# A change to a kernel

A Trainium2 kernel in raw Bass. Each change is traced through the code before it is run; then its result is given, and at the end why.

## The inputs

From the reference program:

~~~python
D_MODEL = 1024
BATCH = 1
SEQ = 512
DEPTH = 1
RET_HEADS = 4
RET_DK = 64
RET_DV = 128
RET_CHUNK = 128
DSA_HEADS = 8
DSA_KV_HEADS = 2
DSA_HD = 64
IDX_HEADS = 8
IDX_HD = 64
TOPK_MAX = 256
Q_BLOCK = 128
N_EXPERTS = 32
TOP_K = 4
D_EXPERT = D_MODEL
SWIGLU_LIMIT = 7.0
SWIGLU_ALPHA = 1.702
MOE_BLOCK = 128
EPS = 1e-6
RET_W = RET_HEADS * RET_DV
DSA_W = DSA_HEADS * DSA_HD
MIX_W = RET_W + DSA_W
IN_SPLITS = (RET_HEADS * RET_DK,
             RET_HEADS * RET_DK,
             RET_W,
             RET_W,
             DSA_HEADS * DSA_HD,
             DSA_KV_HEADS * DSA_HD,
             DSA_KV_HEADS * DSA_HD,
             IDX_HEADS * IDX_HD,
             IDX_HD,
             IDX_HEADS)
IN_COLS = sum(IN_SPLITS)
kernel_name = 'hybrid_retention_dsa_moe_layer'
_drawn_inputs = setup_inputs
def setup_inputs(seed: int = 0) -> dict:
    key = jax.random.key(seed)
    ks = jax.random.split(key, 16)
    f32 = jnp.float32
    def nrm(k, shape, scale):
        return jax.random.normal(k, shape, f32) * scale
    return {
        'x': nrm(ks[0], (BATCH, SEQ, D_MODEL), 1.0),
        'c': nrm(ks[1], (BATCH, D_MODEL), 1.0),
        'ada_w': nrm(ks[2], (DEPTH, D_MODEL, 6 * D_MODEL), 0.5 * D_MODEL ** -0.5),
        'ada_b': nrm(ks[3], (DEPTH, 6 * D_MODEL), 0.02),
        'norm1_g': 1.0 + nrm(ks[4], (DEPTH, D_MODEL), 0.02),
        'w_in': nrm(ks[5], (DEPTH, D_MODEL, IN_COLS), D_MODEL ** -0.5),
        'mix_scale': 1.0 + nrm(ks[6], (DEPTH, MIX_W), 0.02),
        'w_o': nrm(ks[7], (DEPTH, MIX_W, D_MODEL), MIX_W ** -0.5),
        'norm2_g': 1.0 + nrm(ks[8], (DEPTH, D_MODEL), 0.02),
        'router_w': nrm(ks[9], (DEPTH, D_MODEL, N_EXPERTS), D_MODEL ** -0.5),
        'router_b': nrm(ks[10], (DEPTH, N_EXPERTS), 0.01),
        'w_gu': nrm(ks[11], (DEPTH, N_EXPERTS, D_MODEL, 2 * D_EXPERT), D_MODEL ** -0.5),
        'b_gu': nrm(ks[12], (DEPTH, N_EXPERTS, 2 * D_EXPERT), 0.01),
        'w_down': nrm(ks[13], (DEPTH, N_EXPERTS, D_EXPERT, D_MODEL), D_EXPERT ** -0.5),
        'b_down': nrm(ks[14], (DEPTH, N_EXPERTS, D_MODEL), 0.01),
        'final_g': 1.0 + nrm(ks[15], (D_MODEL,), 0.02),
    }
def setup_inputs(seed=0):
    import zlib
    import numpy as np
    out = dict(_drawn_inputs(seed))
    spreads = {}
    factors = {'norm1_g': 3.105,
     'mix_scale': 6.937,
     'norm2_g': 11.527,
     'router_b': 21.462,
     'b_gu': 43.538,
     'b_down': 180.167,
     'final_g': 22.802}
    for name, (base, spread) in spreads.items():
        noise = np.random.default_rng([zlib.crc32(name.encode()), seed]).standard_normal(out[name].shape)
        drawn = base * np.exp(spread * noise) if base else spread * noise
        out[name] = __import__('jax').numpy.asarray(drawn.astype(out[name].dtype))
    for name, factor in factors.items():
        out[name] = (out[name] * factor).astype(out[name].dtype)
    return out
~~~

## The kernel

This version passes the check below. Parts that the changes do not touch are left out, as marked.

~~~python
import math
from contextlib import ExitStack
import numpy as np
import concourse.bass as bass
from concourse import mybir
ALU = mybir.AluOpType
ACT = mybir.ActivationFunctionType
AX = mybir.AxisListType
F32 = mybir.dt.float32
F32R = mybir.dt.float32r
BF16 = mybir.dt.bfloat16
I32 = mybir.dt.int32
U32 = mybir.dt.uint32
P = 128
D = 1024
S = 512
T = S // P
KD = D // P
EPS = 1e-6
RH, RDV = 4, 128
AH, AG, HD = 8, 2, 64
# ... lines 22 to 24 left out
K = 4
# ... lines 26 to 33 left out
LOG_G = [math.log1p(-2.0 ** (-5 - h)) for h in range(RH)]
SLOPE = [2.0 ** (-8.0 * (h + 1) / AH) for h in range(AH)]
# ... lines 36 to 43 left out
PARTS = 4
HALF = SLOT // 2
AHEAD = 4
# ... lines 47 to 54 left out
A_AV = A_AK + 1
A_AQ = A_AV + 1
A_VT = A_AQ + 1
# ... lines 58 to 77 stand in the diff
          w_gu, b_gu, w_down, b_down, final_g, out):
    x = x.rearrange("b s d -> (b s) d")
    out = out.rearrange("b s d -> (b s) d")
    ada_w, w_in, w_o, router_w = ada_w[0], w_in[0], w_o[0], router_w[0]
    w_gu, b_gu, w_down, b_down = w_gu[0], b_gu[0], w_down[0], b_down[0]
    xn2_dram = nc.dram_tensor("xn2_rows", (S, D), F32, kind="Internal").ap()
    g_dram = nc.dram_tensor("g_rows", (2, D), F32, kind="Internal").ap()
    y_dram = nc.dram_tensor("expert_rows", (S * K, D), F32, kind="Internal").ap()
    ctx = ExitStack()
    with ctx:
        def sb(name, shape, dt=F32):
            return ctx.enter_context(nc.sbuf_tensor(name, shape, dt))
        def sem(name):
            return ctx.enter_context(nc.semaphore(name))
        banks = ctx.enter_context(nc.psum_tensor("bank", [P, 4096], F32))
        bank = [banks[:, 512 * i:512 * i + 512] for i in range(8)]
# ... lines 94 to 97 left out
        area_at = nc.sbuf_base - 4 * AREA
        def view(at, *dims):
            n = int(np.prod(dims))
            assert at + n <= AREA, (at, dims)
            v = area[:, at:at + n]
            if len(dims) == 2:
                v = v.rearrange("p (a b) -> p a b", a=dims[0])
            if len(dims) == 3:
                v = v.rearrange("p (a b c) -> p a b c", a=dims[0], b=dims[1])
# ... lines 107 to 113 stand in the diff
        rv = view(5120, T, 512)
        rgs = view(7168, T, 512)
        av = view(9216, T, 128)
        iw = view(9728, T, IH)
        iwT = view(16672, S)[0:IH, :]
        avT = view(7168, S)
        xn = view(3072, T, D)
        h_whole = [view(0 if k < 4 else 7168, 4, S)[:, k % 4, :] for k in range(KD)]
        acc = view(9760, 4096)
# ... lines 123 to 131 stand in the diff
        score = view(16672, 1152)
        SC_AT = [None, 0, 256, 640]
        work = view(17824, 512)
        decay = view(15136, RH, S)
# ... lines 136 to 155 left out
        ident = sb("ident", [P, P])
# ... lines 157 to 160 left out
        after = dist[:, P:2 * P]
# ... lines 162 to 166 left out
        epsc = sb("epsc", [P, 1])
        vecT = sb("vecT", [P, 72])
# ... lines 169 to 173 left out
        a1 = sb("a1", [P, KD])
        a2 = sb("a2", [P, KD])
        ss = sb("ss", [P, 16])
# ... lines 177 to 185 stand in the diff
        idxf = sb("idxf", [P, T * K])
        dgate = sb("dgate", [P, T, K])
# ... lines 188 to 196 left out
        gidx = sb("gidx", [P, 1], U32)
        sidx = sb("sidx", [P, 1], U32)
        with ExitStack() as projecting:
            w_hi = projecting.enter_context(nc.sbuf_tensor("w_hi", [P, AHEAD, HALF], F32R))
            w_lo = projecting.enter_context(nc.sbuf_tensor("w_lo", [P, AHEAD, HALF], F32R))
        e_hi = sb("e_hi", [P, PARTS, SLOT], F32R)
        e_lo_at = [nc.sbuf_base, nc.sbuf_base + 4 * SLOT, area_at, area_at + 4 * SLOT]
        e_lo = [nc.alloc_sbuf_tensor_at(f"e_lo{n}", [P, SLOT], F32R, offset=at) for n, at in enumerate(e_lo_at)]
        act_hi = nc.alloc_sbuf_tensor_at("act_hi", [P, KD, P], F32R, offset=area_at + 4 * 5632)
        act_lo = nc.alloc_sbuf_tensor_at("act_lo", [P, KD, P], F32R, offset=area_at + 4 * 6656)
# ... lines 207 to 212 stand in the diff
            ro = hT[:, 0:4, :].rearrange("p t (h e) -> p t h e", h=RH)
        x_hi = sb("x_hi", [P, KD, P], F32R)
# ... lines 215 to 235 left out
        act_full, act_taken = sem("act_full"), sem("act_taken")
        dve_full, dve_taken = sem("dve_full"), sem("dve_taken")
# ... lines 238 to 245 left out
        decay_raw, decay_ready = sem("decay_raw"), sem("decay_ready")
        g_bias_in, g_stored = sem("g_bias_in"), sem("g_stored")
# ... lines 248 to 255 stand in the diff
        places_ready, places_used = sem("places_ready"), sem("places_used")
        table_in, table_full = sem("table_in"), sem("table_full")
# ... lines 258 to 268 left out
        prod_ready, y_ready = sem("prod_ready"), sem("y_ready")
# ... lines 270 to 289 left out
        QUERY = [A_AQ] + [A_VT + 1 + m for m in range(3)]
# ... lines 291 to 300 left out
        def abank(j):
            return bank[j % 3]
        def hbank(k):
            return bank[1 + k % 7]
        def dbank(j):
            return bank[3] if j == D_RG + T - 1 else bank[4 + j % 3]
        class Opening:
            def __init__(self, i):
                self.i, self.n0 = i, CHUNKS * i
            def at(self, c):
# ... lines 311 to 316 left out
        class Later:
            def __init__(self, i):
                self.i = i
            def at(self, c):
# ... lines 321 to 326 left out
        def rows_of(t):
            rows = ring[:, t * K * D:(t + 1) * K * D] if t < T - 1 else ring_more[:]
# ... lines 329 to 333 left out
        def _(sp):
# ... lines 335 to 341 left out
            def load(n, dst, src):
                sp.dma_start(dst, src).then_inc(landed[n % SLOTS], 16)
# ... lines 344 to 346 left out
            WIN_COLS = [None, 2304, 2560, 2048, None, None, 0, 256, 1024, 1280, 512, 768]
            def slot_free(n):
# ... lines 349 to 351 left out
                elif which == "B":
                    k, half = divmod(LOAD_B.index(n), 2)
# ... lines 354 to 356 left out
            def w_in_load(i, n):
# ... lines 358 to 361 left out
                    load(n, d[:, :, 128:136], win[:, :, 2880:2888])
                elif i in (4, 5):
# ... lines 364 to 370 stand in the diff
                                q.then_inc(landed[n % SLOTS], 16)
                            else:
                                q.then_inc(query_in[i - 4], 16)
                else:
                    at = WIN_COLS[i]
                    load(n, wcols(n), win[:, :, at:at + 256])
            for n, which in enumerate(SEQUENCE):
# ... lines 378 to 384 left out
                elif which == "B":
                    k, half = divmod(LOAD_B.index(n), 2)
# ... lines 387 to 393 left out
            def down_chunk(period, c, q, e):
                s = period.raw_slot(c)
                src = w_down[e, 2 * q * P:(2 * q + 2) * P, :].rearrange("(p k) n -> p k n", k=2)
                sp.dma_start(raw(s).rearrange("p (k n) -> p k n", k=2), src).then_inc(raw_in[s], 16)
            def raw_free(period, c):
                sp.wait_ge(lo_ready, period.at(c) - (SLOTS - 1))
            def opening(i, e):
                period = Opening(i)
                for c in range(GU):
# ... lines 403 to 408 left out
                    elif c == 5:
                        sp.wait_ge(dve_full, D_["o31"] + 1)
# ... lines 411 to 450 left out
        def _(pool):
            steps = [0]
            def done(ins):
                steps[0] += 1
                ins.then_inc(pool_step, 1)
                pool.wait_ge(pool_step, steps[0])
            done(nc.gpsimd.memset(ones[:], 1.0))
            done(nc.gpsimd.memset(epsc[:], EPS))
            done(nc.gpsimd.memset(future[:], 0.0))
            done(nc.gpsimd.affine_select(out=ident[:], in_=ones[:], compare_op=ALU.is_equal, fill=0.0, base=0,
# ... lines 461 to 463 left out
            done(nc.gpsimd.iota(dist[:], pattern=[[1, S]], base=-384, channel_multiplier=-1,
# ... lines 465 to 467 left out
            for b in range(4):
                done(nc.gpsimd.iota(eid[32 * b:32 * b + 32, :], pattern=[[0, 1]], base=0, channel_multiplier=1,
# ... lines 470 to 475 stand in the diff
                pool.wait_ge(rest_scaled, i + 1)
                if k > 0:
                    pool.wait_ge(rest_used[half], k)
                nc.gpsimd.tensor_tensor(o, slot(LOAD_B[n]), o, ALU.add).then_inc(rest_used[half], 1)
# ... lines 480 to 483 left out
            pool.wait_ge(dve_taken, D_RG + T)
            nc.gpsimd.iota(decay[:, RH - 1, :], pattern=[[1, S]], base=0, channel_multiplier=-1,
                           allow_small_or_imprecise_dtypes=True).then_inc(decay_raw, 1)
            for h in range(RH):
# ... lines 488 to 499 left out
            pool.wait_ge(dve_taken, D_GROW + 4)
            pool.dma_start(g_dram.rearrange("(o a) d -> o (a d)", o=1), g_vals).then_inc(g_stored, 16)
# ... lines 502 to 508 stand in the diff
                pool.dma_start(b_raw[32 * j:32 * j + 32, 0:2048], b_gu).then_inc(bias_in, 16)
                pool.dma_start(b_raw[32 * j:32 * j + 32, 2048:3072], b_down).then_inc(bias_in, 16)
# ... lines 511 to 518 left out
            last_token, last_row = pool.to_reg(S - 1), pool.to_reg(S * K - 1)
# ... lines 520 to 523 left out
            def choose_bias(sel, at, ready):
                pool.tensor_copy(sel[:], hot96[:, at].broadcast_to((96, P))).then_inc(ready, 1)
# ... lines 526 to 543 left out
            def store(i, before, now):
                pool.wait_ge(d_bias_used, i)
                choose_bias(sel_d, now, sel_d_ready)
                pool.wait_ge(y_ready, i + 1)
# ... lines 548 to 583 left out
        def _(a):
            steps = [0]
            def done(ins):
                steps[0] += 1
                ins.then_inc(act_step, 1)
                a.wait_ge(act_step, steps[0])
            def copy(dst, src, scale=1.0):
                return nc.scalar.activation(dst, src, ACT.Copy, scale=scale)
            def affine(dst, src, scale, bias):
                return nc.scalar.activation(dst, src, ACT.Identity, scale=scale, bias=bias)
            a.wait_ge(small_in, 16 * 5)
            nc.scalar.activation(csig[:], cs[:], ACT.Sigmoid).then_inc(csig_ready, 1)
            for t in range(T):
# ... lines 597 to 603 stand in the diff
                copy(xn[:, t, :], xs[:, t, :], ri[:, t:t + 1]).then_inc(xn_ready, 1)
            j = A_VEC
            a.wait_ge(act_full, j + 1)
            copy(vecT[:], abank(j)[:, 0:72]).then_inc(act_taken, 1)
            def rest_scale(low, high):
                for n in B_POOL:
                    k, r = n // 2, LOAD_B[n]
                    if low < r < high:
                        a.wait_ge(landed[r % SLOTS], 16 * (r // SLOTS + 1))
                        copy(slot(r), slot(r), sc_c[:, k:k + 1]).then_inc(rest_scaled, 1)
            def w_hi_part(h):
# ... lines 615 to 625 left out
                copy(split_half(w_hi, h), w_half(h)).then_inc(w_hi_ready, 1)
# ... lines 627 to 629 left out
            for k in range(KD):
                j = A_HT + k
                a.wait_ge(act_full, j + 1)
                if k < H_DVE:
                    affine(h_hi[:, k, :], hbank(k)[:], a1[:, k:k + 1], modA[:, k:k + 1]).then_inc(act_taken, 1)
                else:
                    affine(h_whole[k], hbank(k)[:], a1[:, k:k + 1], modA[:, k:k + 1]).then_inc(act_taken, 1)
                    a.wait_ge(act_taken, j + 1)
                    copy(h_hi[:, k, :], h_whole[k]).then_inc(h_hi_ready, 1)
            for h in range(2, AHEAD):
                w_hi_part(h)
            def take(j, dst, scale=1.0, src=None):
                a.wait_ge(act_full, j + 1)
                copy(dst, abank(j)[:] if src is None else src, scale).then_inc(act_taken, 1)
            take(A_IK, ikT)
            w_hi_part(4)
            take(A_IW, iwT, 1.0, abank(A_IW)[0:IH, :])
            w_hi_part(5)
            for m in range(4):
                take(A_IQ + m, iqT[:, m, :])
                w_hi_part(6 + m)
            take(A_IT, iw, W_IDX, abank(A_IT)[:, 0:T * IH].rearrange("p (t h) -> p t h", t=T))
            for n in range(3 * IH):
                t = 1 + n // IH
                a.wait_ge(act_full, A_SC + n + 1)
                if n >= 3:
                    a.wait_ge(rel_added, n - 2)
                nc.scalar.activation(rel[:, n % 3, 0:(t + 1) * P], abank(A_SC + n)[:, 0:(t + 1) * P],
                                     ACT.Relu).then_inc(act_taken, 1)
            take(A_AK, akT)
            w_hi_part(10)
# ... lines 661 to 667 stand in the diff
            for m in range(2):
                take(A_RQ + m, rqT[:, m, :])
                w_hi_part(16 + m)
            for m in range(2):
                take(A_RK + m, rkT[:, m, :], HD ** -0.5)
# ... lines 673 to 676 left out
            def sigmoid_rg(t):
                a.wait_ge(dve_full, D_RG + t + 1)
                if t >= 2:
                    a.wait_ge(dve_taken, D_RG + t - 1)
                nc.scalar.activation(rel[:, t % 2, :], dbank(D_RG + t)[:], ACT.Sigmoid).then_inc(rgsig_ready, 1)
# ... lines 682 to 684 left out
            for c in range(2):
                for t in range(T):
                    take(A_RV + c * T + t, rv[:, t, 256 * c:256 * c + 256], 1.0, abank(A_RV + c * T + t)[:, 0:256])
# ... lines 688 to 690 left out
            for h in range(RH):
                nc.scalar.activation(decay[:, h, :], decay[:, RH - 1, :], ACT.Exp,
                                     scale=LOG_G[h]).then_inc(decay_raw, 1)
            for h in range(RH):
                b = bank[3 + 4 * (h % 2)]
                a.wait_ge(ro_full, h + 1)
                for n in range(T):
# ... lines 698 to 730 stand in the diff
                nc.scalar.activation(rt[:, t:t + 1], ss[:, t:t + 1], ACT.Sqrt, scale=1.0 / D,
                                     bias=epsc[:]).then_inc(rms_root, 1)
                a.wait_ge(rms_inv, 2 + t)
                copy(xn2[:, t, :], xs[:, t, :], ri[:, t:t + 1]).then_inc(xn2_ready, 1)
            def h2(t):
                for half in range(2):
                    j = A_H2 + 2 * t + half
                    a.wait_ge(act_full, j + 1)
                    for q in range(4):
                        k = 4 * half + q
                        last = affine(hT[:, k, t * P:(t + 1) * P], abank(j)[:, q * P:(q + 1) * P], a2[:, k:k + 1],
                                      modB[:, k:k + 1])
                    last.then_inc(act_taken, 1)
# ... lines 744 to 751 left out
            def hi(period, c):
                a.wait_ge(*period.landed(c))
                if period.i is not first or c >= PARTS:
                    a.wait_ge(chunk_used, period.at(c) - (PARTS - 1))
                copy(e_hi[:, c % PARTS, :], raw(period.raw_slot(c))).then_inc(hi_ready, 1)
            def x_parts(i):
                for half in range(2):
# ... lines 759 to 765 left out
                    copy(x_hi[:, 4 * half:4 * half + 4, :], xgT[:, 4 * half:4 * half + 4, :]).then_inc(xhi_ready, 1)
# ... lines 767 to 771 left out
            def sigmoid(i):
                a.wait_ge(gate_ready, i + 1)
                nc.scalar.activation(sg, gc, ACT.Sigmoid, scale=ALPHA).then_inc(sig_ready, 1)
            def rows_out():
                copy(ys, banks[:, 2048:3072]).then_inc(y_ready, 1)
# ... lines 777 to 825 left out
            for t in range(T):
                a.wait_ge(x3_ready, 2 * t + 2)
                done(nc.scalar.activation(rows_of(t)[:, 1, :], xs[:, t, :], ACT.Square, accum_out=ss[:, t:t + 1]))
                nc.scalar.activation(rt[:, t:t + 1], ss[:, t:t + 1], ACT.Sqrt, scale=1.0 / D,
                                     bias=epsc[:]).then_inc(last_root, 1)
        @block.tensor
        def _(pe):
            def free(j):
                if j >= 3:
                    pe.wait_ge(act_taken, j - 2)
            def dfree(j):
                if j >= 3 and j != D_RG + T - 1:
                    pe.wait_ge(dve_taken, j - 2)
# ... lines 839 to 880 left out
            for n in range(3 * IH):
                t, h = 1 + n // IH, n % IH
                j = A_SC + n
                lo = HD * (h % 2)
                free(j)
                pe.matmul(abank(j)[:, 0:(t + 1) * P], iqT[lo:lo + HD, h // 2, t * P:(t + 1) * P],
                          ikT[lo:lo + HD, 0:(t + 1) * P], start=True, stop=True).then_inc(act_full, 1)
# ... lines 888 to 891 left out
            pe.wait_ge(act_taken, A_AV + 1)
            for t in range(T):
                mm = pe.transpose(abank(A_VT)[:, t * P:(t + 1) * P], avT[:, t * P:(t + 1) * P], ident[:])
            mm.then_inc(act_full, 1)
# ... lines 896 to 901 left out
            def by_token(o, h, t):
                pair, rows = slice(h % AHEAD, h % AHEAD + 2), slice(t * P, (t + 1) * P)
# ... lines 904 to 908 left out
            for c in range(2):
                pe.wait_ge(w_lo_ready, 16 + 2 * c + 2)
                for t in range(T):
                    mm = by_token(dbank(D_RG + t)[:, 256 * c:256 * c + 256], 16 + 2 * c, t)
                    if c == 1:
                        mm.then_inc(dve_full, 1)
                if c == 0:
                    mm.then_inc(rg_half, 1)
            for c in range(2):
                pe.wait_ge(w_lo_ready, 20 + 2 * c + 2)
                for t in range(T):
                    j = A_RV + c * T + t
                    free(j)
                    by_token(abank(j)[:, 0:256], 20 + 2 * c, t).then_inc(act_full, 1)
# ... lines 923 to 928 left out
            for n, at in enumerate((0, 512, 3072, 3584)):
                j = D_GROW + n
                dfree(j)
                pe.matmul(dbank(j)[0:1, :], ones[:, 0:1], acc[:, at:at + 512], start=True,
                          stop=True).then_inc(dve_full, 1)
            pe.wait_ge(act_taken, A_RV + 2 * T)
            for h in range(RH):
                lo = HD * (h % 2)
                for m in range(T):
                    j = D_RS + h * T + m
                    dfree(j)
                    pe.matmul(dbank(j)[:, 0:RS_W[m]], rkT[lo:lo + HD, h // 2, m * P:(m + 1) * P],
                              rqT[lo:lo + HD, h // 2, m * P:S], start=True, stop=True).then_inc(dve_full, 1)
                b = bank[3 + 4 * (h % 2)]
                if h >= 2:
                    pe.wait_ge(ro_taken, h - 1)
                elif h == 1:
                    pe.wait_ge(affine_ready, 2)
                pe.wait_ge(dve_taken, D_RS + h * T + T)
                for n in range(T):
                    for m in range(n + 1):
                        at = RS_AT[m] + (n - m) * P
# ... lines 951 to 1002 stand in the diff
                for k in range(KD):
                    n = LOAD_O[k // 2]
# ... lines 1005 to 1007 left out
                    mm = pe.matmul(dbank(j)[:], hT[:, k, t * P:(t + 1) * P], w[:, k % 2, q * 512:(q + 1) * 512],
# ... lines 1009 to 1011 left out
                mm.then_inc(dve_full, 1)
            def turn_rows(t):
                pe.wait_ge(xn2_ready, t + 1)
                for half in range(2):
                    j = A_H2 + 2 * t + half
                    free(j)
                    for q in range(4):
                        at = (4 * half + q) * P
                        mm = pe.transpose(abank(j)[:, q * P:(q + 1) * P], xn2[:, t, at:at + P], ident[:])
                    mm.then_inc(act_full, 1)
            def router_logits(t):
                pe.wait_ge(act_taken, A_H2 + 2 * t + 2)
# ... lines 1024 to 1030 left out
                mm.then_inc(dve_full, 1)
            def counts(t):
# ... lines 1033 to 1038 left out
                mm.then_inc(dve_full, 1)
# ... lines 1040 to 1071 left out
            pe.transpose(bank[1][:, 0:P], tabT, ident[:]).then_inc(table_full, 1)
# ... lines 1073 to 1091 left out
            def gate_up(period):
# ... lines 1093 to 1100 left out
                for c in range(GU):
                    pe.wait_ge(lo_ready, period.at(c) + 1)
                    for b in range(4):
                        cols = slice(b * 512, b * 512 + 512)
                        hi, lo = e_hi[:, c % PARTS, cols], e_lo[c % PARTS][:, cols]
# ... lines 1106 to 1109 left out
            def down(period, c0):
# ... lines 1111 to 1118 left out
                for n in range(DN):
                    c = c0 + n
                    pe.wait_ge(lo_ready, period.at(c) + 1)
                    for k in range(2):
                        kk = 2 * n + k
                        for q in range(2):
                            cols = slice(k * D + q * 512, k * D + q * 512 + 512)
                            hi, lo = e_hi[:, c % PARTS, cols], e_lo[c % PARTS][:, cols]
# ... lines 1127 to 1182 left out
        def _(v):
            steps = [0]
            def done(ins):
                steps[0] += 1
                ins.then_inc(dve_step, 1)
                v.wait_ge(dve_step, steps[0])
            tt, ts, stt = nc.vector.tensor_tensor, nc.vector.tensor_scalar, nc.vector.scalar_tensor_tensor
# ... lines 1190 to 1223 left out
            for k in range(KD):
                if k < H_DVE:
                    v.wait_ge(act_taken, A_HT + k + 1)
                    ts(h_whole[k], hbank(k)[:], a1[:, k:k + 1], modA[:, k:k + 1], ALU.mult,
                       ALU.add).then_inc(h_copied, 1)
# ... lines 1229 to 1231 left out
                tt(h_lo[:, k, :], h_whole[k], h_hi[:, k, :].bitcast(F32), ALU.subtract).then_inc(h_lo_ready, 1)
            for h in range(2, 10):
                w_lo_part(h)
            for n in range(3 * IH):
# ... lines 1236 to 1238 left out
                v.wait_ge(act_taken, A_SC + n + 1)
                stt(out=o, in0=rel[:, n % 3, 0:w], scalar=iw[:, t, h:h + 1],
                    in1=future[:, S - w:S] if h == 0 else o, op0=ALU.mult, op1=ALU.add).then_inc(rel_added, 1)
                v.wait_ge(rel_added, n + 1)
            def lo(period, c):
                v.wait_ge(hi_ready, period.at(c) + 1)
                tt(e_lo[c % PARTS][:], raw(period.raw_slot(c)), e_hi[:, c % PARTS, :].bitcast(F32),
                   ALU.subtract).then_inc(lo_ready, 1)
            def x_rest(i):
                for half in range(2):
                    v.wait_ge(xhi_ready, i * 2 + (half + 1))
                    at = slice(4 * half, 4 * half + 4)
                    tt(x_lo[:, at, :], xgT[:, at, :], x_hi[:, at, :].bitcast(F32), ALU.subtract).then_inc(xlo_ready, 1)
            def act_rest(i):
                for half in range(2):
                    v.wait_ge(ahi_ready, i * 2 + (half - 1))
                    at = slice(4 * half, 4 * half + 4)
                    tt(act_lo[:, at, :], bank[6 + half].rearrange("p (k n) -> p k n", k=4),
                       act_hi[:, at, :].bitcast(F32), ALU.subtract).then_inc(alo_ready, 1)
# ... lines 1258 to 1272 left out
            for t in range(T):
                v.wait_ge(rgsig_ready, t + 1)
                tt(rgs[:, t, :], dbank(D_RG + t)[:], rel[:, t % 2, :], ALU.mult).then_inc(dve_taken, 1)
            v.wait_ge(mod_full, 2)
            done(tt(modB[:], bank[7][:, 0:16], vecT[:, 24:40], ALU.add))
            stt(out=a2[:], in0=modB[:, 8:16], scalar=1.0, in1=vecT[:, 56:64], op0=ALU.add,
                op1=ALU.mult).then_inc(affine_ready, 1)
            v.wait_ge(g_bias_in, 32)
            for n in range(4):
                j = D_GROW + n
                v.wait_ge(dve_full, j + 1)
                tt(g_vals[:, n * 512:(n + 1) * 512], dbank(j)[0:1, :], g_bias[:, n * 512:(n + 1) * 512],
                   ALU.add).then_inc(dve_taken, 1)
            v.wait_ge(decay_ready, RH)
            for h in range(RH):
                if h >= 2:
                    v.wait_ge(ro_full, h - 1)
                for m in range(T):
                    j = D_RS + h * T + m
# ... lines 1292 to 1327 stand in the diff
                o = xs[:, t, q * 512:(q + 1) * 512]
                v.wait_ge(dve_full, j + 1)
                tt(tmp, dbank(j)[:], g_row[:, q * 512:(q + 1) * 512], ALU.mult).then_inc(dve_taken, 1)
                v.wait_ge(dve_taken, j + 1)
                tt(o, o, tmp, ALU.add).then_inc(x2_ready, 1)
                v.wait_ge(x2_ready, 2 * t + q + 1)
            def inverse(t):
                v.wait_ge(rms_root, 2 + t)
                nc.vector.reciprocal(ri[:, t:t + 1], rt[:, t:t + 1]).then_inc(rms_inv, 1)
            def choose(t):
                j = D_[f"l{t}"]
                v.wait_ge(dve_full, j + 1)
                tt(lgt[:, t, :], dbank(j)[:, 0:E], rb[:], ALU.add).then_inc(dve_taken, 1)
                v.wait_ge(dve_taken, j + 1)
# ... lines 1342 to 1347 left out
                nc.vector.tensor_reduce(hot32[:, t, :], o.rearrange("p k e -> p e k"), AX.X,
                                        ALU.add).then_inc(hot_ready, 1)
            def place(t):
                c4 = slice(t * K, (t + 1) * K)
                j = D_[f"c{t}"]
                v.wait_ge(dve_full, j + 1)
                tt(hotC, hot[:, c4, :], dbank(j)[:, 0:E].unsqueeze(1).broadcast_to((P, K, E)),
                   ALU.mult).then_inc(dve_taken, 1)
                v.wait_ge(dve_taken, j + 1)
# ... lines 1357 to 1367 left out
                at = (t % 2) * K
# ... lines 1369 to 1526 left out
~~~

## The check

Each version is built for the chip and then run in the instruction-level simulator with its race detector on. The run must end, and the outputs must be finite and agree with the reference within bounds. A version can fail by a data race, a semaphore race, a deadlock, NaN or inf, wrong values, a read of memory that it has not written, or a refusal by the build. The simulator fills memory that was never written with NaN and refuses most reads of bytes that still belong to an earlier tile.

## Change 1, to the kernel above

~~~diff
--- before.py
+++ after.py
@@ -58,20 +58,21 @@
 A_RQ = A_VT + 4
 A_RK = A_RQ + 2
 A_RV = A_RK + 2
-A_PT = A_RV + 2 * T
-A_MIX = A_PT + T * AH
-A_H2 = A_MIX + KD
+A_MIX = A_RV + 2 * T
+A_H2 = A_MIX + RH
 D_RG = 0
 D_GROW = D_RG + T
 D_RS = D_GROW + 4
-D_QK = D_RS + T * RH
-D_WO = D_QK + T * AH
+D_WO = D_RS + T * RH
 AFTER_MIX = [f"o{t}{q}" for t in range(T - 1) for q in range(2)] + ["l0", "o30", "c0", "l1", "o31"]
 AFTER_MIX += ["c1", "l2", "l3", "c2", "c3"]
 D_ = {name: D_WO + n for n, name in enumerate(AFTER_MIX)}
 W_HALVES = 24
 B_POOL = [n for n in range(2 * KD) if n % 2 or n >= 12]
-RET_FROM = 12
+PAIRS = [(q, 4 + (q ^ 1)) for q in range(4)]
+STEPS = 4 * T
+TURN_LAG, VALUE_LAG = 3, 5
+RET_FROM = 5
 SPLIT_EVERY = 3
 H_DVE = 5
 def build(nc, x, c, ada_w, ada_b, norm1_g, w_in, mix_scale, w_o, norm2_g, router_w, router_b,
@@ -107,7 +108,6 @@
             return v
         iqT = view(0, 4, S)
         rqT, rkT = view(0, 2, S), view(1024, 2, S)
-        att = view(0, T, 512)
         ikT = view(2048, S)
         akT = view(2560, S)
         aqT = view(3072, 4, S)
@@ -123,9 +123,7 @@
         RS_W = [S - P * m for m in range(T)]
         RS_AT = [sum(RS_W[:m]) for m in range(T)]
         rs = view(9760, 2, sum(RS_W))
-        lg = view(9760, 3, S)
-        pr = view(9760 + 1536, 3, S)
-        prT = view(15136, 3, S)
+        pr = view(9760, 4, 2, S)
         NEG_AT = [0, 128, 384, 768]
         neg = view(13856, 1280)
         rel = view(15136, 3, S)
@@ -177,9 +175,10 @@
         rt = sb("rt", [P, 16])
         ri = sb("ri", [P, 16])
         mx8 = sb("mx8", [P, 8])
-        nmax = sb("nmax", [P, 4])
-        psum_ = sb("psum_", [P, AH, T])
-        pinv = sb("pinv", [P, AH, T])
+        nmax = sb("nmax", [P, 4, 2])
+        psum_ = sb("psum_", [P, 4, 2])
+        pinv = sb("pinv", [P, 4, 2])
+        q_scale = sb("q_scale", [P, 4])
         rb = sb("rb", [P, E])
         top8 = sb("top8", [P, T, 8])
         idx8 = sb("idx8", [P, T, 8], U32)
@@ -207,6 +206,8 @@
         with ExitStack() as first:
             h_lo = first.enter_context(nc.sbuf_tensor("h_lo", [P, KD, S], F32R))
             h_hi = first.enter_context(nc.sbuf_tensor("h_hi", [P, KD, S], F32R))
+        prT_at = nc.sbuf_base
+        prT = nc.alloc_sbuf_tensor_at("prT", [P, 4, T, S], F32, offset=prT_at)
         ring_more = sb("ring_more", [P, 2 * SLOT])
         with ExitStack() as second:
             hT = second.enter_context(nc.sbuf_tensor("hT", [P, KD, S], F32))
@@ -248,8 +249,11 @@
         g1_in = sem("g1_in")
         ro_full, ro_taken, ro_summed, ret_ready = (sem("ro_full"), sem("ro_taken"), sem("ro_summed"),
                                                    sem("ret_ready"))
-        nmax_ready, prob_ready, pv_full, pv_taken = (sem("nmax_ready"), sem("prob_ready"),
-                                                     sem("pv_full"), sem("pv_taken"))
+        scales_ready = sem("scales_ready")
+        logits_full, logits_taken, prob_ready = sem("logits_full"), sem("logits_taken"), sem("prob_ready")
+        inv_ready, norm_ready, turned_full = sem("inv_ready"), sem("norm_ready"), sem("turned_full")
+        turned_even, turned_odd = sem("turned_even"), sem("turned_odd")
+        values_full, values_taken = sem("values_full"), sem("values_taken")
         x2_ready, xn2_ready, xn2_stored = sem("x2_ready"), sem("xn2_ready"), sem("xn2_stored")
         router_in = sem("router_in")
         hot_ready = sem("hot_ready")
@@ -364,7 +368,7 @@
                     d = wcols(n)
                     for a in range(2):
                         for b in range(2):
-                            at = 1536 + (4 * b + 2 * (i - 4) + a) * HD
+                            at = 1536 + PAIRS[2 * (i - 4) + a][b] * HD
                             q = sp.dma_start(d[:, :, (2 * a + b) * HD:(2 * a + b + 1) * HD],
                                              win[:, :, at:at + HD])
                             if (a, b) == (1, 1):
@@ -470,6 +474,11 @@
                                     allow_small_or_imprecise_dtypes=True))
             nc.gpsimd.memset(flag[0:32, :], 0.0).then_inc(consts_ready, 1)
             done(nc.gpsimd.memset(acc[:, 2048:4096], 0.0))
+            for m, pair in enumerate(PAIRS):
+                for b, h in enumerate(pair):
+                    nc.gpsimd.memset(q_scale[HD * b:HD * b + HD, m:m + 1],
+                                     HD ** -0.5 / SLOPE[h]).then_inc(scales_ready, 1)
+                    pool.wait_ge(scales_ready, 2 * m + b + 1)
             for i, n in enumerate(B_POOL):
                 k, half = n // 2, n % 2
                 o = acc[:, 2048 * half:2048 * half + 2048]
@@ -502,7 +511,8 @@
             pool.wait_ge(g_stored, 16)
             pool.wait_ge(ro_taken, RH)
             pool.dma_start(g_row, g_dram[0].partition_broadcast(P)).then_inc(g1_in, 16)
-            pool.wait_ge(act_taken, A_MIX + KD)
+            pool.wait_ge(act_taken, A_MIX + RH)
+            pool.wait_ge(values_taken, 4)
             pool.dma_start(rw, router_w.rearrange("(k p) e -> p k e", p=P)).then_inc(router_in, 16)
             pool.dma_start(rb[:], router_b[0].partition_broadcast(P)).then_inc(router_in, 16)
             for j in range(3):
@@ -597,7 +607,7 @@
                 a.wait_ge(x_in[t], 16)
                 done(nc.scalar.activation(xn[:, t, :], xs[:, t, :], ACT.Square, accum_out=ss[:, t:t + 1]))
             a.wait_ge(consts_ready, 1)
-            copy(nmax[:, 0:1], ident[:, 0:1]).then_inc(y_ready, 1)
+            copy(nmax[:, 0, 0:1], ident[:, 0:1]).then_inc(y_ready, 1)
             nc.scalar.activation(rt[:, 0:T], ss[:, 0:T], ACT.Sqrt, scale=1.0 / D, bias=epsc[:]).then_inc(rms_root, 1)
             a.wait_ge(rms_inv, 1)
             for t in range(T):
@@ -661,7 +671,9 @@
             take(A_AV, avT)
             w_hi_part(11)
             for m in range(4):
-                take(QUERY[m], aqT[:, m, :], HD ** -0.5)
+                if m == 0:
+                    a.wait_ge(scales_ready, AH)
+                take(QUERY[m], aqT[:, m, :], q_scale[:, m:m + 1])
                 w_hi_part(12 + m)
                 if m == 0:
                     take(A_VT, av, 1.0, abank(A_VT)[:].rearrange("p (t n) -> p t n", t=T))
@@ -698,33 +710,39 @@
                     done(nc.scalar.activation(sq[:, 0:P], b[:, n * P:(n + 1) * P], ACT.Square,
                                               accum_out=ss[:, n * RH + h:n * RH + h + 1]))
                 copy(ro[:, :, h, :], b[:].rearrange("p (t e) -> p t e", t=T)).then_inc(ro_taken, 1)
-            order = [(t, h) for t in range(T) for h in range(AH)]
-            def probs(n):
-                t, h = order[n]
-                w = (t + 1) * P
-                a.wait_ge(nmax_ready, n + 1)
-                if n >= 3:
-                    a.wait_ge(act_full, A_PT + n - 3 + 1)
-                nc.scalar.activation(pr[:, n % 3, 0:w], lg[:, n % 3, 0:w], ACT.Exp, bias=nmax[:, n % 4:n % 4 + 1],
-                                     accum_out=psum_[:, h, t:t + 1]).then_inc(prob_ready, 1)
-            def turned(n):
-                w = (order[n][0] + 1) * P
-                j = A_PT + n
-                a.wait_ge(act_full, j + 1)
-                if n >= 3:
-                    a.wait_ge(pv_full, n - 2)
-                copy(prT[:, n % 3, 0:w], abank(j)[:, 0:w]).then_inc(act_taken, 1)
-            for n in range(len(order) + 1):
-                if n == RET_FROM - 4:
+            def probs(i):
+                w = (i % T + 1) * P
+                for b in range(2):
+                    a.wait_ge(logits_taken, 2 * i + b + 1)
+                    p = pr[:, i % 4, b, 0:w]
+                    nc.scalar.activation(p, p, ACT.Exp, scale=-1.0, bias=nmax[:, i % 4, b:b + 1],
+                                         accum_out=psum_[:, i % 4, b:b + 1]).then_inc(prob_ready, 1)
+            def turned(i):
+                q, t = divmod(i, T)
+                a.wait_ge(turned_full, 2 * i + 1)
+                if q >= 2:
+                    a.wait_ge(values_full, q - 1)
+                copy(prT[:, 2 * (q % 2), 0:t + 1, t * P:(t + 1) * P],
+                     bank[4][:, 0:(t + 1) * P].rearrange("p (m n) -> p m n", n=P)).then_inc(turned_even, 1)
+            def values_out(half):
+                a.wait_ge(values_full, 2 * half + 2)
+                for n in range(2):
+                    k = 4 + 2 * n + half
+                    copy(hT[:, k, :], bank[6 + n][:], vecT[:, 64 + k:65 + k]).then_inc(values_taken, 1)
+            for i in range(STEPS + VALUE_LAG):
+                if i == RET_FROM - 2:
                     nc.scalar.activation(rt[:], ss[:], ACT.Sqrt, scale=1.0 / RDV, bias=epsc[:]).then_inc(ro_summed, 1)
-                if n < len(order):
-                    probs(n)
-                if n >= 1:
-                    turned(n - 1)
-            for k in range(KD):
+                if i < STEPS:
+                    probs(i)
+                if TURN_LAG <= i < STEPS + TURN_LAG:
+                    turned(i - TURN_LAG)
+                if i - VALUE_LAG == 2 * T:
+                    values_out(0)
+            for k in range(RH):
                 j = A_MIX + k
                 a.wait_ge(act_full, j + 1)
                 copy(hT[:, k, :], abank(j)[:], vecT[:, 64 + k:65 + k]).then_inc(act_taken, 1)
+            values_out(1)
             def normal(t):
                 a.wait_ge(x2_ready, 2 * t + 2)
                 done(nc.scalar.activation(xn2[:, t, :], xs[:, t, :], ACT.Square, accum_out=ss[:, t:t + 1]))
@@ -951,52 +969,59 @@
                         mm = pe.matmul(b[:, n * P:(n + 1) * P], rs[:, h % 2, at:at + P],
                                        rv[:, m, h * P:(h + 1) * P], start=(m == 0), stop=(m == n))
                 mm.then_inc(ro_full, 1)
-            order = [(t, h) for t in range(T) for h in range(AH)]
-            def logits(n):
-                t, h = order[n]
-                lo = HD * (h // 4)
-                dfree(D_QK + n)
-                pe.matmul(dbank(D_QK + n)[:, 0:(t + 1) * P], aqT[lo:lo + HD, h % 4, t * P:(t + 1) * P],
-                          akT[lo:lo + HD, 0:(t + 1) * P], start=True, stop=True).then_inc(dve_full, 1)
-            def turn_probs(n):
-                t, h = order[n]
-                free(A_PT + n)
-                pe.wait_ge(prob_ready, n + 1)
-                for m in range(t + 1):
-                    mm = pe.transpose(abank(A_PT + n)[:, m * P:(m + 1) * P], pr[:, n % 3, m * P:(m + 1) * P],
-                                      ident[:])
-                mm.then_inc(act_full, 1)
-            def values(n):
-                t, h = order[n]
-                if h == 0 and t >= 2:
-                    pe.wait_ge(pv_taken, t - 1)
-                if n == 0:
-                    pe.wait_ge(ro_taken, RH)
-                pe.wait_ge(act_taken, A_PT + n + 1)
-                g = h // 4
-                for m in range(t + 1):
-                    mm = pe.matmul(bank[3 + 4 * (t % 2)][:, h * HD:(h + 1) * HD], prT[:, n % 3, m * P:(m + 1) * P],
-                                   av[:, m, g * HD:(g + 1) * HD], start=(m == 0), stop=(m == t))
-                mm.then_inc(pv_full, 1)
-            for n in range(len(order) + 4):
-                if n < len(order):
-                    logits(n)
-                if 2 <= n < len(order) + 2:
-                    turn_probs(n - 2)
-                if n >= 4:
-                    values(n - 4)
-            for k in range(KD):
+            def logits(i):
+                q, t = divmod(i, T)
+                for b in range(2):
+                    u = 2 * i + b
+                    if u >= 4:
+                        pe.wait_ge(logits_taken, u - 3)
+                    lo = HD * b
+                    pe.matmul(bank[u % 4][:, 0:(t + 1) * P], aqT[lo:lo + HD, q, t * P:(t + 1) * P],
+                              akT[lo:lo + HD, 0:(t + 1) * P], start=True, stop=True).then_inc(logits_full, 1)
+            def turn_probs(i):
+                t = i % T
+                for b, taken in enumerate((turned_even, turned_odd)):
+                    pe.wait_ge(norm_ready, 2 * i + b + 1)
+                    if i > 0:
+                        pe.wait_ge(taken, i)
+                    for m in range(t + 1):
+                        mm = pe.transpose(bank[4 + b][:, m * P:(m + 1) * P], pr[:, i % 4, b, m * P:(m + 1) * P],
+                                          ident[:])
+                    mm.then_inc(turned_full, 1)
+            def values(q):
+                pe.wait_ge(turned_even, T * q + T)
+                pe.wait_ge(turned_odd, T * q + T)
+                if q == 2:
+                    pe.wait_ge(values_taken, 2)
+                for m in range(T):
+                    for b, h in enumerate(PAIRS[q]):
+                        at = HD * (h % 2)
+                        mm = pe.matmul(bank[6 + b][at:at + HD, m * P:S], av[:, m, b * HD:(b + 1) * HD],
+                                       prT[:, 2 * (q % 2) + b, m, m * P:S], start=(m == 0), stop=(m == T - 1))
+                mm.then_inc(values_full, 1)
+            def turn_retention(k):
                 j = A_MIX + k
                 free(j)
-                if k == 0:
+                for t in range(T):
+                    mm = pe.transpose(abank(j)[:, t * P:(t + 1) * P], rgs[:, t, k * P:(k + 1) * P], ident[:])
+                mm.then_inc(act_full, 1)
+            pe.wait_ge(act_taken, A_RV + 2 * T)
+            pe.wait_ge(ro_taken, RH)
+            pe.wait_ge(dve_taken, D_RS + T * RH)
+            for i in range(STEPS + VALUE_LAG):
+                if i < STEPS:
+                    logits(i)
+                if i == STEPS:
+                    pe.wait_ge(logits_taken, 2 * STEPS)
                     pe.wait_ge(ret_ready, T * RH)
-                if k == 4:
-                    pe.wait_ge(pv_taken, T)
-                for t in range(T):
-                    src = rgs[:, t, k * P:(k + 1) * P] if k < 4 else att[:, t, (k - 4) * P:(k - 3) * P]
-                    mm = pe.transpose(abank(j)[:, t * P:(t + 1) * P], src, ident[:])
-                mm.then_inc(act_full, 1)
-            pe.wait_ge(act_taken, A_MIX + KD)
+                    for k in range(RH):
+                        turn_retention(k)
+                if TURN_LAG <= i < STEPS + TURN_LAG:
+                    turn_probs(i - TURN_LAG)
+                if i >= VALUE_LAG and (i - VALUE_LAG) % T == T - 1:
+                    values((i - VALUE_LAG) // T)
+            pe.wait_ge(act_taken, A_MIX + RH)
+            pe.wait_ge(values_taken, 4)
             def mixed(t, q):
                 j = D_[f"o{t}{q}"]
                 dfree(j)
@@ -1292,36 +1317,50 @@
                     v.wait_ge(dve_full, j + 1)
                     tt(rs[:, h % 2, RS_AT[m]:RS_AT[m] + RS_W[m]], dbank(j)[:, 0:RS_W[m]],
                        decay[:, h, 0:RS_W[m]], ALU.mult).then_inc(dve_taken, 1)
-            order = [(t, h) for t in range(T) for h in range(AH)]
-            def rows(t):
-                v.wait_ge(prob_ready, AH * (t + 1))
-                done(nc.vector.reciprocal(pinv[:, :, t:t + 1], psum_[:, :, t:t + 1]))
-                v.wait_ge(pv_full, AH * (t + 1))
-                tt(att[:, t, :].rearrange("p (h d) -> p h d", h=AH),
-                   bank[3 + 4 * (t % 2)][:].rearrange("p (h d) -> p h d", h=AH),
-                   pinv[:, :, t:t + 1].broadcast_to((P, AH, HD)), ALU.mult).then_inc(pv_taken, 1)
+            def biased(i):
+                q, t = divmod(i, T)
+                w = (t + 1) * P
+                if i >= 4:
+                    v.wait_ge(turned_full, 2 * i - 6)
+                for b, h in enumerate(PAIRS[q]):
+                    u = 2 * i + b
+                    v.wait_ge(logits_full, u + 1)
+                    nc.vector.tensor_tensor_reduce(out=pr[:, i % 4, b, 0:w], in0=bank[u % 4][:, 0:w],
+                                                   in1=neg[:, NEG_AT[t]:NEG_AT[t] + w], scale=-SLOPE[h], scalar=3.0e38,
+                                                   op0=ALU.add, op1=ALU.min,
+                                                   accum_out=nmax[:, i % 4, b:b + 1]).then_inc(logits_taken, 1)
+            def normalised(i):
+                w = (i % T + 1) * P
+                v.wait_ge(prob_ready, 2 * i + 2)
+                nc.vector.reciprocal(pinv[:, i % 4, :], psum_[:, i % 4, :]).then_inc(inv_ready, 1)
+                v.wait_ge(inv_ready, i + 1)
+                for b in range(2):
+                    p = pr[:, i % 4, b, 0:w]
+                    ts(p, p, pinv[:, i % 4, b:b + 1], None, ALU.mult).then_inc(norm_ready, 1)
+            def turned(i):
+                q, t = divmod(i, T)
+                v.wait_ge(turned_full, 2 * i + 2)
+                if q >= 2:
+                    v.wait_ge(values_full, q - 1)
+                nc.vector.tensor_copy(prT[:, 2 * (q % 2) + 1, 0:t + 1, t * P:(t + 1) * P],
+                                      bank[5][:, 0:(t + 1) * P].rearrange("p (m n) -> p m n",
+                                                                          n=P)).then_inc(turned_odd, 1)
             v.wait_ge(ro_full, RH)
-            for n, (t, h) in enumerate(order):
-                w = (t + 1) * P
-                v.wait_ge(dve_full, D_QK + n + 1)
-                if n >= 3:
-                    v.wait_ge(prob_ready, n - 2)
-                stt(out=lg[:, n % 3, 0:w], in0=neg[:, NEG_AT[t]:NEG_AT[t] + w], scalar=SLOPE[h],
-                    in1=dbank(D_QK + n)[:, 0:w], op0=ALU.mult, op1=ALU.add).then_inc(dve_taken, 1)
-                v.wait_ge(dve_taken, D_QK + n + 1)
-                nc.vector.tensor_reduce(nmax[:, n % 4:n % 4 + 1], lg[:, n % 3, 0:w], AX.X, ALU.max,
-                                        negate=True).then_inc(nmax_ready, 1)
-                if n == RET_FROM:
+            for i in range(STEPS + TURN_LAG):
+                if i < STEPS:
+                    biased(i)
+                if i == RET_FROM:
                     v.wait_ge(ro_summed, 1)
                     done(nc.vector.reciprocal(ri[:], rt[:]))
-                for r in range(2 * (n - RET_FROM), 2 * (n - RET_FROM) + 2):
+                for r in range(2 * (i - RET_FROM), 2 * (i - RET_FROM) + 2):
                     if 0 <= r < T * RH:
                         o = rgs[:, r // RH, (r % RH) * P:(r % RH + 1) * P]
                         stt(out=o, in0=ro[:, r // RH, r % RH, :], scalar=ri[:, r:r + 1], in1=o,
                             op0=ALU.mult, op1=ALU.mult).then_inc(ret_ready, 1)
-                if h == 4 and t >= 1:
-                    rows(t - 1)
-            rows(T - 1)
+                if 1 <= i < STEPS + 1:
+                    normalised(i - 1)
+                if i >= TURN_LAG:
+                    turned(i - TURN_LAG)
             v.wait_ge(g1_in, 16)
             def residual(t, q):
                 j = D_[f"o{t}{q}"]
~~~

### Trace

1. The diff in order.
 - Constants: `A_PT` and `D_QK` go. `A_MIX = A_RV + 2 * T`, `A_H2 = A_MIX + RH`. `PAIRS`, `STEPS` 16, lags 3 and 5, and `RET_FROM` 5 arrive.
 - Views: `att`, `lg` and the old `prT` go; `pr` is (4, 2, S) at 9760.
 - Small tiles: `nmax`, `psum_`, `pinv` are reshaped and `q_scale` is new.
 - `prT` [P, 4, T, S] is placed at `nc.sbuf_base`, before `ring_more` and `hT`.
 - New semaphores for logits, turns, values and scales.
 - SP loads queries in pair order; Pool fills `q_scale` and also waits on `values_taken`.
 - ACT, PE and DVE loops are rewritten over 16 steps of two heads.

2. Arithmetic. Queries are scaled by `HD ** -0.5 / SLOPE[h]`. `biased` forms (logit/slope + neg) × (−slope), the negated biased logit, and takes its minimum. Exp uses `scale=-1.0, bias=nmax`, so the result is exp(logit − max). Pair 0 is (0, 5): head 0 in partitions 0-63 and head 5 in 64-127, matching `lo = HD * b` and the two KV groups. The signs and heads agree.

3. `q_scale`: eight memsets, each incrementing `scales_ready`; ACT waits for `AH` = 8 before m = 0. Every byte is written before its first read.

4. `pr` takes 4·2·512 = 4096 words, 9760 to 13856, and `neg` starts at 13856. Does it hit `rs`, 9760 to 12320? DVE holds `v.wait_ge(ro_full, RH)` before writing, so the PE reads are over. `acc` had its last printed PE reads in the four D_GROW matmuls, whose results DVE has consumed. Closed.

5. Logit banks: u uses `bank[u % 4]`. At u = 4 PE waits `logits_taken` 1; at u = 31 it waits 28, which covers u = 27. Initial users of banks 0-7 are covered by `act_taken`, `ro_taken` and the full `dve_taken` wait. The small tiles rotate by four; `normalised(i-1)` has waited for the Exps of earlier steps before a slot returns. Closed.

6. Value banks: q = 0 writes bank 6 partitions 0-63 and bank 7 partitions 64-127; q = 1 writes the complements. That gives hT blocks 4 and 6, as `k = 4 + 2 * n + half` names. q = 2 waits `values_taken` 2. The value columns `m*P:S` of `prT[:, ., m]` were written by steps t ≥ m. Closed.

7. Where does `prT` lie? SLOT is 2048 words: a down chunk is two rows of 1024, and `ring_more[:]` stands for K·D = 4096 words. `prT` is 4·4·512 = 8192 words from the base left after `first` closes. `ring_more` takes words 0 to 4096 of the same range and `hT` takes 4096 to 8192. Hence `prT[:, 2]` is words 4096 to 6144, exactly `hT[:, 0:4, :]`, which is `ro`. `prT[:, 3]` is `hT[:, 4:8, :]`.

8. Is `ro` dead when q = 1 turns are written into `prT[:, 2]`? DVE reads `ro[:, r // RH, r % RH, :]` with r = 2(i−5) and the next, for i = 5 to 12. ACT writes slot 2 in `turned(4)` to `turned(7)`.
 - `turned(4)`, ACT trip 7, writes block m = 0, columns 0-127, the bytes of r = 0. DVE read it at i = 5, before `biased(7)`, which ACT's `probs(7)` waited for. Ordered.
 - `turned(5)`, trip 8, writes r = 1 and 5. `probs(8)` waits for `biased(8)`, after DVE's trip 7 with r = 4, 5. Ordered.
 - `turned(6)`, trip 9, writes r = 2, 6 and 10. `probs(9)` waits for `logits_taken` 20, from `biased(9)`, after r ≤ 7. r = 10 is read in DVE trip 10.

9. Could another wait order `turned(6)` with r = 10? ACT also waits `turned_full` 13; PE gave that after `norm_ready` 13, from DVE trip 7. In the other direction, before r = 10 DVE waits `turned_full` 14, `logits_full` 22 and `prob_ready` 18. None follows `turned_even` 7: PE waits for that only in `turn_probs(7)`, after `logits(10)`. Neither direction is ordered. `turned(7)` repeats it on r = 11 and 15. The accesses are an ACT write and a DVE read of the same SBUF bytes; the Trainium skill's overview of the architecture says engines are ordered only by semaphores.

10. The same alias reaches further. `values_out(0)` writes `hT[:, 4, :]`, then DVE's `turned(12)` writes `prT[:, 3, 0, 0:128]`, the same bytes.

11. PE trip 16 calls `turn_retention` for k = 0 to 3 with `free(A_MIX + k)`. At k = 3 this is `act_taken` ≥ A_MIX + 1. ACT has reached A_MIX after the `A_RV` takes, and its next increment is the copy for k = 0, after its whole 21-trip loop. In ACT trip 16 `turned(13)` waits `turned_full` 27, while PE has given 26 through `turn_probs(12)`; `turn_probs(13)` stands after `turn_retention`. Each waits for the other: a certain deadlock, should the run get that far.

12. Do the value waits stall earlier? `values(0)` and `values(1)` come at PE trips 8 and 12; ACT `turned(8)` needs `values_full` 1 and `values_out(0)` needs 2. Both are supplied. So the run reaches trip 9 to 10, where step 9 applies, well before trip 16.

13. Weighing. Two independent faults appear. The deadlock at PE trip 16 is certain if execution continues. The unordered pair on `ro` is present on every schedule and is met six trips earlier, with the race detector on. The expected first report is the data race between ACT's `prT` copy and DVE's read of `ro`; the remaining doubt is whether the stall is reported instead.

Verdict before the run: it fails with a data race (chance of passing: 2 in 100).

### Result

The version failed with a data race.

~~~text
RaceCondition: Single-core race (core 0)
READ(hT) without proper synchronization with prior op WRITE(prT_55) which is Activation instruction #163, but this READ is only synchronized with Activation instructions through #160.
Prior Instruction I-1240 : ACT Activation wait:S[turned_full]>=13 out=[dt.float32@prT_55_set+4352:[[8192, 128], [512, 3], [1, 128]]] in=[dt.float32@bank_set+2048:[[4096, 128], [1, 384]], 0, 1, 0] func=ActivationFunctionType.Copy  update:S[turned_even]++1
Current Instruction I-4846 : DVE TensorScalarPtr out=[dt.float32@area_set+8448:[[18440, 128], [1, 128]]] in=[dt.float32@hT_set+1280:[[4096, 128], [1, 128]], dt.float32@ri_set+10:[[16, 128], [1, 1]], dt.float32@area_set+8448:[[18440, 128], [1, 128]]] op0=AluOpType.mult reverse0=False op1=AluOpType.mult reverse1=False apply_transpose=False is_tensor_scalar_addr=False is_scalar_tensor_tensor=True is_tensor_tensor_scan=False negate_second_output=False  update:S[ret_ready]++1
~~~

## Trying a fix

Steps 8 and 9 name this fault: Activation #163 is `turned(6)`, writing from `prT_55_set+4352`; the DVE read at `hT_set+1280`, with `ri_set+10`, is r = 10. Steps 10 and 11 are mended too, as is the retention copies' overwrite of `prT[:, 2]` before `values(3)`.

~~~diff
--- before.py
+++ after.py
@@ -208,5 +208,6 @@
             h_hi = first.enter_context(nc.sbuf_tensor("h_hi", [P, KD, S], F32R))
         prT_at = nc.sbuf_base
-        prT = nc.alloc_sbuf_tensor_at("prT", [P, 4, T, S], F32, offset=prT_at)
+        prT = nc.alloc_sbuf_tensor_at("prT", [P, 3, T, S], F32, offset=prT_at)
+        prT_slot = [prT[:, n, :, :] for n in range(3)] + [view(0, T, S)]
         ring_more = sb("ring_more", [P, 2 * SLOT])
         with ExitStack() as second:
@@ -739,9 +740,9 @@
                 if i - VALUE_LAG == 2 * T:
                     values_out(0)
+            values_out(1)
             for k in range(RH):
                 j = A_MIX + k
                 a.wait_ge(act_full, j + 1)
                 copy(hT[:, k, :], abank(j)[:], vecT[:, 64 + k:65 + k]).then_inc(act_taken, 1)
-            values_out(1)
             def normal(t):
                 a.wait_ge(x2_ready, 2 * t + 2)
@@ -998,5 +999,5 @@
                         at = HD * (h % 2)
                         mm = pe.matmul(bank[6 + b][at:at + HD, m * P:S], av[:, m, b * HD:(b + 1) * HD],
-                                       prT[:, 2 * (q % 2) + b, m, m * P:S], start=(m == 0), stop=(m == T - 1))
+                                       prT_slot[2 * (q % 2) + b][:, m, m * P:S], start=(m == 0), stop=(m == T - 1))
                 mm.then_inc(values_full, 1)
             def turn_retention(k):
@@ -1012,13 +1013,12 @@
                 if i < STEPS:
                     logits(i)
-                if i == STEPS:
-                    pe.wait_ge(logits_taken, 2 * STEPS)
-                    pe.wait_ge(ret_ready, T * RH)
-                    for k in range(RH):
-                        turn_retention(k)
                 if TURN_LAG <= i < STEPS + TURN_LAG:
                     turn_probs(i - TURN_LAG)
                 if i >= VALUE_LAG and (i - VALUE_LAG) % T == T - 1:
                     values((i - VALUE_LAG) // T)
+            pe.wait_ge(logits_taken, 2 * STEPS)
+            pe.wait_ge(ret_ready, T * RH)
+            for k in range(RH):
+                turn_retention(k)
             pe.wait_ge(act_taken, A_MIX + RH)
             pe.wait_ge(values_taken, 4)
@@ -1343,5 +1343,5 @@
                 if q >= 2:
                     v.wait_ge(values_full, q - 1)
-                nc.vector.tensor_copy(prT[:, 2 * (q % 2) + 1, 0:t + 1, t * P:(t + 1) * P],
+                nc.vector.tensor_copy(prT_slot[2 * (q % 2) + 1][:, 0:t + 1, t * P:(t + 1) * P],
                                       bank[5][:, 0:(t + 1) * P].rearrange("p (m n) -> p m n",
                                                                           n=P)).then_inc(turned_odd, 1)
@@ -1353,5 +1353,5 @@
                     v.wait_ge(ro_summed, 1)
                     done(nc.vector.reciprocal(ri[:], rt[:]))
-                for r in range(2 * (i - RET_FROM), 2 * (i - RET_FROM) + 2):
+                for r in range(8 * (i - RET_FROM), 8 * (i - RET_FROM) + 8):
                     if 0 <= r < T * RH:
                         o = rgs[:, r // RH, (r % RH) * P:(r % RH + 1) * P]
~~~

All `ro` reads now end in DVE trip 6, and `probs(7)` waits for `biased(7)` before `turned(4)` writes. The fourth slot takes words 0 to 2048, where `att` lay. `values_out(1)` waits for `values_full` 4 before the retention copies overwrite `prT[:, 2]`, and the retention turns follow the PE loop, which removes the stall. Left-out writers of those bytes and the unseen numerical result remain the risks; passing is likely. Chance of passing: 77 in 100.

The patched version passed the check.

The run confirms the version as a whole, not each hunk alone, and it was not run on a chip. The patch cures the fault: the reads of `ro` finish before the first write over them. It gives up the spread of the retention multiplies over eight trips and the retention turns inside PE's loop, which now follow `values(3)`. No further place to mend shows in the printed lines.

## Why change 1 failed

The deciding rule is the Trainium skill's architecture overview: engines are ordered only by semaphores. Before the change no such order was needed, since `prT` was `view(15136, 3, S)` in `area`, apart from `ro`. A chip would be exposed too: if ACT writes first, `ro` holds probabilities.

The trace in hindsight. The forecast before the first run was right: the race came first. Steps 7 to 9 decided it.

One clause of step 9 is false: `turned(7)` repeats the race on r = 11 but not on r = 15. DVE reads r = 15 in trip 12, after `biased(12)` has waited for `turned_full` 18. PE gives that in `turn_probs(8)`, which has waited for `turned_even` 8, so the read always follows the write of `turned(7)`, when the bytes hold probabilities: a fault, but not a race.

Step 7 inferred SLOT as 2048 words from hints, its definition being left out. The third block of the write starts at 4352 + 2 · 512 = 5376, and with the read's 1280 the offsets, 5376 − 1280 = 4096, agree with `hT` lying 4096 words in.

The deadlock of step 11 holds on recount, but no run showed it. No step saw that the retention copies could overwrite `prT[:, 2]` before `values(3)`; that place lies behind the deadlock, and the patch orders it through `values_out(1)`. The patched version does not have it: `turn_retention` follows PE's loop. The alias of step 10 is gone as well, because the fourth slot now lies in words 0 to 2048 of `area`, off `hT`.

To carry over. When a change places a buffer over bytes that other allocations also cover, compute the overlap in words and list every view of it (here `ro` inside `hT`). Then, for each overwritten block, look for the chain of waits (or an explicit drain) that puts the last read of the old contents before the first write of the new, and check the same when the bytes go back to the other buffer, as in step 10.
